# A change to a kernel

A Trainium2 kernel in raw Bass. Each change is traced through the code before it is run; then its result is given, and at the end why.

## The inputs

From the reference program:

~~~python
D_MODEL = 1024
BATCH = 1
SEQ = 512
DEPTH = 1
GRID_W = 64
CTX_LEN = 256
N_HEADS_NA = 8
HEAD_DIM_NA = 64
WIN_H = 8
WIN_W = 16
NA_QCOLS = 16
NA_KCOLS = 32
N_HEADS_MLA = 8
MLA_Q_RANK = 768
MLA_KV_RANK = 256
MLA_NOPE_DIM = 64
MLA_ROPE_DIM = 32
MLA_V_DIM = 64
D_FF = 2816
ROPE_BASE = 10000.0
RMS_EPS = 1e-6
ATTN_QBLOCK = 128
N_MOD = 9
HALF_STEP = 0.5
NA_WIDTH = N_HEADS_NA * HEAD_DIM_NA
MLA_QK_DIM = MLA_NOPE_DIM + MLA_ROPE_DIM
IN_SPLITS = (NA_WIDTH, 2 * NA_WIDTH, 3 * NA_WIDTH, 3 * NA_WIDTH + MLA_Q_RANK,
             3 * NA_WIDTH + MLA_Q_RANK + MLA_KV_RANK,
             3 * NA_WIDTH + MLA_Q_RANK + MLA_KV_RANK + MLA_ROPE_DIM)
IN_COLS = IN_SPLITS[-1] + 2 * D_MODEL
PLE_DIM = 256
ML_HEADS = 4
ML_DQK = 128
ML_DV = 256
ML_CONV = 4
ML_CHUNK = 64
SW_Q_HEADS = 16
SW_KV_HEADS = 4
SW_HEAD_DIM = 64
SW_WINDOW = 128
D_FF_2 = 4 * D_MODEL
EPS = 1e-6
ML_QK_W = ML_HEADS * ML_DQK
ML_V_W = ML_HEADS * ML_DV
SW_Q_W = SW_Q_HEADS * SW_HEAD_DIM
def setup_inputs(seed=0):
    out = dict(first_inputs(seed))
    for name, value in second_inputs(seed + 1).items():
        if name != "x":
            out[name + "_2"] = value
    return out
def setup_inputs(seed=0):
    import zlib
    import numpy as np
    out = dict(_drawn_inputs(seed))
    spreads = {}
    factors = {'norm_g': 4.601,
     'b_gate': 3.954,
     'g_q_lora': 8.0,
     'g_kv_lora': 8.0,
     'rpb': 8.0,
     'mlstm_norm_g_2': 4.099,
     'sinks_2': 36.306,
     'norm_ple_g_2': 35.088}
    for name, (base, spread) in spreads.items():
        noise = np.random.default_rng([zlib.crc32(name.encode()), seed]).standard_normal(out[name].shape)
        drawn = base * np.exp(spread * noise) if base else spread * noise
        out[name] = jnp.asarray(drawn.astype(out[name].dtype))
    for name, factor in factors.items():
        out[name] = (out[name] * factor).astype(out[name].dtype)
    return out
~~~

## The kernel

This version passes the check below. Parts that the changes do not touch are left out, as marked.

~~~python
from contextlib import ExitStack
import numpy as np
import concourse.bass as bass
from concourse import mybir
F32 = mybir.dt.float32
ALU = mybir.AluOpType
ACT = mybir.ActivationFunctionType
AX = mybir.AxisListType
P = 128
D = 1024
KC = D // P
S = 512
CTX = 256
T = S + CTX
EPS = 1e-6
NEG = -1e30
N_MOD = 9
GRID_W, GRID_H = 64, 8
N_BLK, Q_COLS, K_COLS, WIN_W = 4, 16, 32, 16
K_START = [min(max(j * Q_COLS - WIN_W // 2, 0), GRID_W - K_COLS) for j in range(N_BLK)]
NA_HEADS, NA_D = 8, 64
ML_Q_RANK, ML_KV_RANK, NOPE, ROPE, V_D = 768, 256, 64, 32, 64
QK_D = NOPE + ROPE
QR, KVR = ML_Q_RANK // P, ML_KV_RANK // P
FF = 2816 // P
FF2 = 4 * D // P
RPB_H, RPB_W = 15, 31
BIAS_W = K_COLS + Q_COLS
X_HEADS, X_DK, X_DV = 4, 128, 256
SW_HEADS, SW_KV, SW_D, SW_W = 16, 4, 64, 128
# ... lines 31 to 37 stand in the diff
    ("if_m", 1, KC * 36), ("o_m", 4, UNIT), ("merge2", 16, UNIT), ("out2", 4, UNIT), ("up3", 16, UNIT),
    ("down3", 16, UNIT), ("ple", 8, 10 * P),
]
BASE, _n = {}, 0
for _name, _count, _floats in UNITS:
    BASE[_name] = _n
# ... lines 44 to 51 left out
PARAM, N_PARAM = _places([("b_ada", 2 * N_MOD * KC), ("norm_g", 2 * 6 * KC), ("b_gate", 2 * KC), ("g_q", QR),
                          ("g_kv", KVR), ("mix_g", KC), ("mlstm_g", KC), ("mlp_g", KC), ("ple_g", KC),
                          ("final_g", KC), ("conv", 4 * KC), ("sinks", SW_HEADS), ("b_if", 2), ("eps", 1)])
CONST, N_CONST = _places([("ident", P), ("ones", P), ("rot", QK_D), ("cos", S), ("sin", S), ("select", 4 * P),
                          ("na_mask", N_BLK * K_COLS), ("sw_mask", 2 * P), ("causal", P)])
LAT = [(0, S, 0)]
# ... lines 58 to 64 stand in the diff
        def sem(name):
            return ctx.enter_context(nc.semaphore(name))
        def view(t, at, a, b):
            return t[:, at:at + a * b].rearrange("p (a b) -> p a b", a=a)
        bank = ctx.enter_context(nc.psum_tensor("banks", [P, 8, 512], F32))
        x_t = sb("residual", KC * T)
        h_t = sb("normed", KC * T)
        big = sb("big", 20736)
        ring = sb("weight_ring", RING * UNIT)
        sq_t = sb("scratch_a", 2 * T)
        tmp_t = sb("scratch_b", 2 * T)
        rs = sb("rstd", T)
        prm = sb("params_sb", N_PARAM)
        cst = sb("consts_sb", N_CONST)
        bias_t = sb("rpb_rows", NA_HEADS * GRID_H * BIAS_W)
# ... lines 80 to 87 stand in the diff
        X = view(x_t, 0, KC, T)
        H = view(h_t, 0, KC, T)
        SQ = view(sq_t, 0, 2, T)
        TMP = view(tmp_t, 0, 2, T)
        SQ5 = view(sq_t, 0, 3, S)
        TMP5 = view(tmp_t, 0, 3, S)
# ... lines 94 to 101 stand in the diff
            return cst[0:rows, CONST[name] + i:CONST[name] + i + n]
        ident, ones = con("ident", 0, P), con("ones", 0, P)
        eps = par("eps")
        HID = view(big, 0, FF, T)
        QA = view(big, 0, 4, S)
        KA = view(big, 2048, 4, T)
        VA = view(big, 5120, 4, N_BLK * 256 + CTX)
        CQ = view(big, 10240, QR, S)
        CKV = view(big, 13312, KVR, T)
        KR = big[:, 14848:14848 + T]
# ... lines 112 to 121 left out
        QS = view(big, 8192, 8, S)
        KS = view(big, 12288, SW_KV, S)
        VS = view(big, 14336, 4, 256)
        YA = view(big, 15360, 8, S)
        MR2 = view(big, 0, KC, S)
        ROWS = view(big, 12288, 6, S)
        ACOL = big[:, 19456:19456 + 16].rearrange("p (c h) -> p c h", c=4)
# ... lines 129 to 142 stand in the diff
        n0 = st("norm_0", "sq", "sq_used", "root", "scaled", "ready")
        na, nb = (st(f"norm_{n}", "y_root", "xnew", "sq", "sq_used", "root", "scaled", "ready") for n in ("a", "b"))
        nmix = st("norm_mix", "y_root", "xnew", "sq", "sq_used", "root", "ready")
        nmlp, nple, nfin = stages(3, "norm_late", "xnew", "sq", "sq_used", "root", "ready")
        proj = st("proj", "done", "act", "dve")
        vt = st("vt", "done", "act", "dve")
# ... lines 149 to 163 left out
        def q_blocks(b):
            dst = QA[:, b, :].rearrange("p (j r c) -> p r j c", j=N_BLK, r=GRID_H)
# ... lines 166 to 171 left out
        def slot(n, at=0, k=UNIT):
            base = (n % RING) * UNIT + at
            return ring[:, base:base + k]
        def rounds(eng, lo, hi, body):
            with eng.Fori(lo, hi) as i:
                body(i)
        @block.sync
        def _(sp):
            def load(n, i, floats):
                if n + (0 if isinstance(i, int) else RING) >= RING:
                    sp.wait_ge(unit_begun, i * RING + (n - RING + 2))
                src = weights[n + RING * i] if isinstance(i, int) else \
                    weights[bass.ds(i * RING + n, 1)].rearrange("o p f -> p (o f)")
# ... lines 185 to 196 stand in the diff
            sp.dma_start(out.rearrange("(k p) t -> p k t", p=P), H[:, :, 0:S]).then_inc(stored, 16)
            sp.wait_ge(stored, 16)
        @block.tensor
        def _(pe):
            def begin(n, i=0):
                pe.wait_ge(landed[n % RING], i * 16 + 16 * (n // RING + 1))
            def mm(o, w, r, start, stop, first=False):
                ins = nc.tensor.matmul(o, w, r, start=start, stop=stop)
                if first:
                    ins.then_inc(unit_begun, 1)
                return ins
            def sum_squares(g, k, parts, banks, count=KC):
                pe.wait_ge(g["sq"], g["base"] + k + 1)
                for (a, b, _), n in zip(parts, banks):
                    last = nc.tensor.matmul(bank[:, n, 0:b - a], ones, SQ[:, k % 2, a:b],
                                            start=(k == 0), stop=(k == count - 1))
                return last
# ... lines 214 to 227 stand in the diff
                        if first and w == 0:
                            pe.wait_ge(ready, len(parts) * (k + 1))
                        for a, b, c in parts:
                            o = bank[:, 3 * s + w, 0:S] if c == 0 else bank[:, 3 * s + 2, w * CTX:(w + 1) * CTX]
                            last = mm(o, slot(n, (w * KC + k) * P, P), H[:, k, a:b], k == 0, k == KC - 1,
                                      w == 0 and k == 0 and c == 0)
                last.then_inc(g["done"], 1)
            def out_chunks(g, free, n, i, o0, tiles, rhs, parts, per_unit, sums=None, peel=False):
                unit = -1
                for j in range(2):
# ... lines 238 to 248 left out
                    last.then_inc(g["done"], 1)
# ... lines 250 to 267 left out
            def merged(g, name, per_branch, branch_a, branch_b):
                for o in range(KC):
# ... lines 270 to 280 left out
                    last.then_inc(g["done"], 1)
            def attention(g, units, exps, scores, pieces, values, s_sets, t_banks, o_banks, per_out):
# ... lines 283 to 286 left out
                for i in range(units + 3):
# ... lines 288 to 291 left out
                    if 2 <= i < units + 2:
                        u = i - 2
                        pe.wait_ge(g["norm"], u + 1)
# ... lines 295 to 302 left out
                    if i >= 3:
                        u = i - 3
                        pe.wait_ge(g["tc"], upto[u + 1])
# ... lines 306 to 342 stand in the diff
                s = b % 3
                parts = LAT if b < 4 or 12 <= b < 18 else BOTH
                if b % 2 == 0:
                    begin(n)
# ... lines 347 to 349 left out
                for k in range(KC):
                    if b == 0:
                        pe.wait_ge(na["ready"], 2 * (k + 1))
# ... lines 353 to 356 left out
                last.then_inc(proj["done"], 1)
            pe.wait_ge(proj["act"], 11)
            pe.wait_ge(proj["dve"], 10)
            for v in range(10):
# ... lines 361 to 364 left out
                last.then_inc(vt["done"], 1)
# ... lines 366 to 459 left out
                      mla_values, 2, (4, 5), 2, 4)
            pe.wait_ge(amla["oc"], NA_HEADS)
            merged(mrg1, "merge1", 4, QA, OM)
# ... lines 463 to 479 stand in the diff
                n = BASE["qk_m"] + b // 2
                if b % 2 == 0:
                    begin(n)
                if b >= 4:
                    pe.wait_ge(conv["mixed"], b - 3)
                for k in range(KC):
                    if b == 0:
                        pe.wait_ge(nmix["ready"], k + 1)
# ... lines 488 to 491 left out
            for b in range(20):
# ... lines 493 to 507 left out
                last.then_inc(prj2["done"], 1)
# ... lines 509 to 515 left out
            def sw_scores(u):
                pair, blk = u // 4, u % 4
# ... lines 518 to 528 left out
            def sw_values(u):
                pair, blk = u // 4, u % 4
# ... lines 531 to 547 left out
            pe.wait_ge(gate["ready"], 1)
# ... lines 549 to 574 left out
            pe.wait_ge(ml["root"], X_HEADS)
            for b in range(8):
# ... lines 577 to 584 left out
                last.then_inc(og["done"], 1)
# ... lines 586 to 589 left out
            def up3_round(i, first=False):
                for j in range(8):
# ... lines 592 to 596 left out
                    for k in range(KC):
                        if first and j == 0:
                            pe.wait_ge(nmlp["ready"], nmlp["base"] + k + 1)
                        last = mm(bank[:, j % 4, :], slot(n, ((j % 2) * KC + k) * P, P), H[:, k, 0:S], k == 0,
                                  k == KC - 1, j % 2 == 0 and k == 0)
                    last.then_inc(up3["done"], 1)
            up3_round(0, True)
# ... lines 604 to 609 stand in the diff
                begin(n)
                if o >= 2:
                    pe.wait_ge(ple["free"], o - 1)
                for k in range(KC):
                    if o == 0:
                        pe.wait_ge(nple["ready"], nple["base"] + k + 1)
                    mm(bank[:, 2 * s, :], slot(n, k * P, P), H[:, k, 0:S], k == 0, k == KC - 1, k == 0)
                for k in range(2):
                    last = mm(bank[:, 2 * s + 1, :], slot(n, (KC + k) * P, P), PE2[:, k, :], k == 0, k == 1)
                last.then_inc(ple["done"], 1)
                if o >= 1:
                    sum_squares(nfin, o - 1, LAT, (6,)).then_inc(nfin["sq_used"], 1)
            sum_squares(nfin, KC - 1, LAT, (6,)).then_inc(nfin["sq_used"], 1)
# ... lines 623 to 635 stand in the diff
                        act.wait_ge(g["xnew"], g["base"] + per_chunk * (k + 1))
                    if k >= 2:
                        act.wait_ge(g["sq_used"], g["base"] + k - 1)
                    A(SQ[:, k % 2, 0:width], X[:, k, 0:width], ACT.Square).then_inc(g["sq"], 1)
            def root(g, parts, banks, signal, features):
                for (a, b, _), n in zip(parts, banks):
                    A(rs[:, a:b], bank[:, n, 0:b - a], ACT.Sqrt, bias=eps, scale=1.0 / features).then_inc(signal, 1)
            def norm(g, parts, shift):
                act.wait_ge(g["sq_used"], g["base"] + KC)
                root(g, parts, (6, 5), g["root"], D)
                if shift is not None:
# ... lines 647 to 652 stand in the diff
                act.wait_ge(prev["sq_used"], prev["base"] + KC)
                root(g, parts, (4, 5), g["y_root"], D)
                norm_squares(g, parts[-1][1], len(parts))
            def swiglu(g, f, j, parts, peeled):
                act.wait_ge(g["done"], f + 1)
                if not peeled:
                    act.wait_ge(g["free"], f - 1)
                A(TMP[:, j, 0:S], bank[:, 3 * j, :], ACT.Silu).then_inc(g["act"], 1)
                if len(parts) == 2:
                    A(TMP[:, j, S:T], bank[:, 3 * j + 2, 0:CTX], ACT.Silu).then_inc(g["act"], 1)
            def down_out(g, o, j, parts, peeled):
                act.wait_ge(g["done"], o + (g["base"] + 1))
# ... lines 665 to 669 left out
                for a, b, c in parts:
                    dst = H[:, o, a:b] if isinstance(o, int) else \
# ... lines 672 to 674 left out
            def down(g, parts):
                def body(i, peeled=False):
                    for j in range(2):
                        down_out(g, 2 * i + j, j, parts, peeled)
                body(0, True)
                rounds(act, 1, KC // 2, body)
            def merge_gates(g, bias):
                for o in range(KC):
                    s = o % 2
                    act.wait_ge(g["done"], g["base"] + o + 1)
                    if o >= 2:
                        act.wait_ge(g["free"], g["base"] + o - 1)
                    for q, dst in ((0, SQ5), (1, TMP5)):
                        b = par("b_gate", q * KC + o) if bias else 0.0
                        A(dst[:, s, :], bank[:, 4 * s + q, :], ACT.Sigmoid, bias=b).then_inc(g["gate"], 1)
            def attention(g, units, exp_rows, pieces, turned_to, t_banks):
# ... lines 691 to 693 left out
                for i in range(units + 2):
# ... lines 695 to 699 left out
                    if i >= 2:
                        u = i - 2
                        if u >= 2:
                            act.wait_ge(g["pv"], u - 1)
                        for q, width in enumerate(pieces(u)):
                            n = upto[u] + q
                            act.wait_ge(g["t"], n + 1)
# ... lines 707 to 713 stand in the diff
                for j in range(2):
                    swiglu(up1, 2 * i + j, j, BOTH, peeled)
            up1_act(0, True)
            rounds(act, 1, FF // 2, up1_act)
# ... lines 718 to 724 stand in the diff
                s = b % 3
                if b < 4:
                    return [q_blocks(b)]
                if 8 <= b < 12:
# ... lines 729 to 731 left out
                dst = KR[0:m, :] if b == 20 else (KA if b < 8 else CKV)[:, b % 4 if b < 12 else b - 18, :]
                return [(dst[:, 0:S], bank[0:m, 2 * s, :]), (dst[:, S:T], bank[0:m, 2 * s + 1, 0:CTX])]
            for b in range(0, 21, 2):
                act.wait_ge(proj["done"], b + 1)
# ... lines 736 to 739 left out
            for v in range(0, 10, 2):
                act.wait_ge(vt["done"], v + 1)
# ... lines 742 to 757 left out
            A(TMP[:, 0, 0:S], bank[:, 0, :], ACT.Sqrt, bias=eps, scale=1.0 / ML_Q_RANK).then_inc(lora["root"], 1)
            act.wait_ge(lora["sq_used"], QR + KVR)
            A(rs[:, 0:S], bank[:, 1, :], ACT.Sqrt, bias=eps, scale=1.0 / ML_KV_RANK).then_inc(lora["root"], 1)
            A(rs[:, S:T], bank[:, 2, 0:CTX], ACT.Sqrt, bias=eps, scale=1.0 / ML_KV_RANK).then_inc(lora["root"], 1)
# ... lines 762 to 765 left out
            for h in range(NA_HEADS):
                act.wait_ge(gen["k"], h + 1)
                A(KM[0:NOPE, h, 0:S], bank[0:NOPE, 2 * (h % 2), :], ACT.Copy)
                A(KM[0:NOPE, h, S:T], bank[0:NOPE, 2 * (h % 2) + 1, 0:CTX], ACT.Copy).then_inc(gen["kc"], 1)
            def mla_exp(u):
                s = u % 2
                A(PM[:, u % 3, :], bank[:, 2 * s:2 * s + 2, :].rearrange("p a b -> p (a b)")[:, 0:T], ACT.Exp,
                  bias=stat_col(u, 0), accum_out=stat_col(u, 2)).then_inc(amla["exp"], 1)
# ... lines 774 to 786 left out
            act.wait_ge(up2["free"], FF)
# ... lines 788 to 790 left out
            for b in range(8):
                act.wait_ge(conv["mixed"], b + 1)
                A(QK[:, b, :], TMP5[:, b % 2, :], ACT.Silu).then_inc(conv["ready"], 1)
            for b in range(0, 20, 2):
                act.wait_ge(prj2["done"], b + 1)
# ... lines 796 to 808 left out
            def sw_exp(u):
                s, lo = u % 3, (P if u % 4 == 0 else 0)
                for e in range(2):
                    A(SQ5[:, s, e * 256 + lo:(e + 1) * 256], bank[:, 2 * s + e, lo:256], ACT.Exp,
                      bias=stat_col(u, e), accum_out=stat_col(u, 2 + e)).then_inc(asw["exp"], 1)
# ... lines 814 to 820 left out
            for h in range(X_HEADS):
# ... lines 822 to 825 left out
                for c in range(4):
# ... lines 827 to 831 left out
                    A(SQ5[:, c % 2, 0:P], SQ5[:, c % 2, 0:P], ACT.Exp, bias=ACOL[:, c, h:h + 1]).then_inc(ml["e"], 1)
# ... lines 833 to 835 left out
                A(TMP5[:, 2, :], bank[:, 6, :], ACT.Abs).then_inc(ml["acc"], 1)
# ... lines 837 to 840 left out
                A(rs[:, 0:S], bank[:, 7, :], ACT.Sqrt, bias=eps, scale=1.0 / X_DV).then_inc(ml["root"], 1)
                act.wait_ge(ml["head"], h + 1)
            for b in range(8):
                act.wait_ge(og["done"], b + 1)
# ... lines 845 to 852 left out
            def up3_act(i, peeled=False):
                for j in range(8):
                    act.wait_ge(up3["done"], 8 * i + j + 1)
                    dst = HID2[:, 8 * i + j, :] if isinstance(i, int) else \
                        HID2[:, bass.ds(8 * i + j, 1), :].rearrange("p o t -> p (o t)")
                    A(dst, bank[:, j % 4, :], ACT.Relu).then_inc(up3["act"], 1)
# ... lines 859 to 861 left out
            for o in range(KC + 1):
                if o < KC:
                    act.wait_ge(ple["done"], o + 1)
# ... lines 865 to 867 left out
                if o >= 1:
# ... lines 869 to 872 left out
                    A(SQ[:, k % 2, 0:S], X[:, k, 0:S], ACT.Square).then_inc(nfin["sq"], 1)
            norm(nfin, LAT, None)
        @block.vector
        def _(dve):
            V = nc.vector
            chain = [0]
            def link(ins):
                chain[0] += 1
                ins.then_inc(dve_c, 1)
                dve.wait_ge(dve_c, chain[0])
            def mark(ins):
                chain[0] += 1
                ins.then_inc(dve_c, 1)
                return chain[0]
            def norm(g, parts, scale, shifted):
                dve.wait_ge(g["root"], g["turn"] + len(parts))
                width = parts[-1][1]
                link(V.reciprocal(rs[:, 0:width], rs[:, 0:width]))
                for k in range(KC):
                    for a, b, col in parts:
                        V.scalar_tensor_tensor(H[:, k, a:b], X[:, k, a:b], scale(k, col), rs[:, a:b], ALU.mult,
                                               ALU.mult).then_inc(g["scaled"] if shifted else g["ready"], 1)
            def post_norm(g, parts, gate_row):
# ... lines 896 to 899 left out
                for k in range(KC + 1):
# ... lines 901 to 907 left out
                    if k >= 1:
                        for a, b, col in parts:
                            dve.wait_ge(dve_c, marks[k - 1, col])
                            V.tensor_tensor(X[:, k - 1, a:b], X[:, k - 1, a:b], TMP[:, (k - 1) % 2, a:b],
                                            ALU.add).then_inc(g["xnew"], 1)
            def modulated(row):
                return lambda k, col: COEF[:, row, k, col:col + 1]
            def plain(name):
                return lambda k, col: par(name, k)
            def mods_of(i):
                return MODS[:, i * KC:(i + 1) * KC, :]
            def norm_g(i):
                return par("norm_g", i * 2 * KC, 2 * KC).rearrange("p (k c) -> p k c", c=2)
            def scale_coef(row, m, g):
# ... lines 922 to 934 stand in the diff
                        HID[:, bass.ds(f, 1), a:b].rearrange("p o t -> p (o t)")
                n = len(parts)
                dve.wait_ge(g["act"], n * f + 1)
                if n == 2:
                    V.tensor_tensor(hid(0, S), TMP[:, j, 0:S], bank[:, 3 * j + 1, :], ALU.mult)
                    dve.wait_ge(g["act"], n * f + 2)
                    V.tensor_tensor(hid(S, T), TMP[:, j, S:T], bank[:, 3 * j + 2, CTX:2 * CTX],
                                    ALU.mult).then_inc(g["free"], 1)
                else:
                    V.tensor_tensor(hid(0, S), TMP[:, j, 0:S], bank[:, 3 * j + 1, :], ALU.mult).then_inc(g["free"], 1)
            def residual_add(g, done, o, j):
                dve.wait_ge(done, o + (g["base"] + 1))
                x = X[:, o, 0:S] if isinstance(o, int) else X[:, bass.ds(o, 1), 0:S].rearrange("p o t -> p (o t)")
                V.tensor_tensor(x, x, bank[:, 2 * j, :], ALU.add).then_inc(g["xnew"], 1)
            def residual_adds(g, done):
                def body(i):
                    for j in range(2):
                        residual_add(g, done, 2 * i + j, j)
                rounds(dve, 0, KC // 2, body)
            def merge(g, dst):
                for o in range(KC):
# ... lines 956 to 960 left out
                    V.tensor_tensor(dst[:, o, :], SQ5[:, s, :], TMP5[:, s, :], ALU.add).then_inc(g["free"], 1)
            def stat_col(u, i, n=1):
                return stat[:, 16 * (u % 4) + i:16 * (u % 4) + i + n]
            def attention(g, units, maxima, normalise, per_out, take):
                for i in range(units + 4):
# ... lines 966 to 969 left out
                    if i < units:
                        dve.wait_ge(g["s"], i + 1)
                        maxima(i)
# ... lines 973 to 1000 stand in the diff
                s = b % 3
                if b < 4:
                    dst, src = q_blocks(b)
                    V.tensor_scalar(dst, src, NA_D ** -0.5, None, ALU.mult).then_inc(proj["dve"], 1)
                elif 8 <= b < 12:
                    for dst, src in v_blocks(b):
                        ins = V.tensor_copy(dst, src)
                    ins.then_inc(proj["dve"], 1)
                elif 12 <= b < 18:
                    V.tensor_copy(CQ[:, b - 12, :], bank[:, 2 * s, :]).then_inc(proj["dve"], 1)
                else:
                    dst = (KA if b < 8 else CKV)[:, b % 4 if b < 12 else b - 18, :]
                    mark(V.tensor_copy(dst[:, 0:S], bank[:, 2 * s, :]))
                    V.tensor_copy(dst[:, S:T], bank[:, 2 * s + 1, 0:CTX]).then_inc(proj["dve"], 1)
            for v in range(1, 10, 2):
                dve.wait_ge(vt["done"], v + 1)
                V.tensor_copy(VN[:, v, :], bank[:, v % 4, :]).then_inc(vt["dve"], 1)
            def na_maxima(u):
                dve.wait_ge(ana["bias"], u + 1)
                ins = V.tensor_tensor(bank[:, NA_S[u % 3], 0:256], bank[:, NA_S[u % 3], 0:256],
                                      bm_t[:, 256 * (u % 2):256 * (u % 2) + 256], ALU.add)
                ins.then_inc(ana["biased"], 1)
                dve.wait_ge(ana["biased"], u + 1)
                V.tensor_reduce(stat_col(u, 0), bank[:, NA_S[u % 3], :], AX.X, ALU.max, negate=True).then_inc(ana["max"], 1)
            def plain_normalise(g, rows, width):
                def run(u):
                    dve.wait_ge(g["exp"], u + 1)
                    link(V.reciprocal(stat_col(u, 3), stat_col(u, 2)))
                    V.tensor_scalar(rows[:, u % 3, 0:width], rows[:, u % 3, 0:width], stat_col(u, 3), None,
                                    ALU.mult).then_inc(g["norm"], 1)
                return run
            def na_take(h):
                e = NA_D * (h % 2)
                dst = QA[e:e + NA_D, h // 2, :].rearrange("p (r j c) -> p j r c", r=GRID_H, j=N_BLK)
# ... lines 1035 to 1038 left out
            dve.wait_ge(lora["root"], 1)
# ... lines 1040 to 1043 left out
            dve.wait_ge(lora["root"], 3)
# ... lines 1045 to 1059 left out
            for h in range(NA_HEADS):
# ... lines 1061 to 1064 left out
                V.tensor_tensor(QM[0:QK_D, h, :], QM[0:QK_D, h, :], TMP5[0:QK_D, h % 2, :],
                                ALU.add).then_inc(gen["q_roped"], 1)
# ... lines 1067 to 1069 left out
            def mla_maxima(u):
                s = u % 2
                V.tensor_reduce(stat_col(u, 0), bank[:, 2 * s:2 * s + 2, :].rearrange("p a b -> p (a b)")[:, 0:T],
                                AX.X, ALU.max, negate=True).then_inc(amla["max"], 1)
# ... lines 1074 to 1088 left out
            for b in range(8):
# ... lines 1090 to 1092 left out
                acc = TMP5[:, b % 2, :]
                link(V.tensor_scalar(acc, bank[:, b % 4, :], par("conv", 4 * b + 3), None, ALU.mult))
                for back in range(1, 4):
                    ins = V.scalar_tensor_tensor(acc[:, back:S], bank[:, b % 4, 0:S - back],
# ... lines 1097 to 1100 left out
            for b in range(1, 20, 2):
# ... lines 1102 to 1108 left out
                elif b == 17:
                    for q in range(4):
                        ins = V.tensor_copy(KS[64 * (q // 2):64 * (q // 2) + 64, 2 + q % 2, :],
# ... lines 1112 to 1120 left out
            V.tensor_scalar(YA[0:4, 1, :], bank[32:36, 6, :], prm[32:36, PARAM["b_if"] + 1:PARAM["b_if"] + 2],
                            None, ALU.add).then_inc(gate["lf"], 1)
            def sw_maxima(u):
                s, pair, lo = u % 3, u // 4, (P if u % 4 == 0 else 0)
# ... lines 1125 to 1132 left out
            def sw_normalise(u):
# ... lines 1134 to 1137 left out
                for e in range(2):
                    p = SQ5[:, u % 3, e * 256 + lo:(e + 1) * 256]
                    ins = V.tensor_scalar(p, p, stat_col(u, 10 + e), None, ALU.mult)
                    if e == 0:
                        mark(ins)
                ins.then_inc(asw["norm"], 1)
# ... lines 1144 to 1153 left out
            V.tensor_tensor(ROWS[0:4, 4, :], ROWS[0:4, 3, :], ROWS[0:4, 5, :], ALU.add).then_inc(gate["rows"], 1)
            dve.wait_ge(gate["cols"], 1)
            V.tensor_copy(ACOL, bank[:, 7, 0:16].rearrange("p (c h) -> p c h", c=4)).then_inc(gate["ready"], 1)
            for h in range(X_HEADS):
                dve.wait_ge(ml["minus_m"], h + 1)
                for c in range(5):
                    if c < 4:
# ... lines 1161 to 1164 left out
                        V.tensor_tensor(SQ5[:, c % 2, 0:P], rs[:, c * P:(c + 1) * P], con("causal", 0, P),
                                        ALU.add).then_inc(ml["diag"], 1)
                    if c >= 1:
# ... lines 1168 to 1172 left out
                        V.scalar_tensor_tensor(TMP5[:, d % 2, 0:S - d * P], bank[:, 2 + d % 2, 0:S - d * P],
                                               X_DK ** -0.5, SQ5[:, d % 2, 0:S - d * P], ALU.mult,
                                               ALU.mult).then_inc(ml["w"], 1)
                dve.wait_ge(ml["floor"], h + 1)
                dve.wait_ge(ml["acc"], h + 1)
# ... lines 1178 to 1180 left out
                V.tensor_tensor(YA[:, 2 * h + 1, :], bank[:, 5, :], SQ5[:, 2, :], ALU.mult).then_inc(ml["num"], 1)
                dve.wait_ge(ml["root"], h + 1)
                link(V.reciprocal(rs[:, 0:S], rs[:, 0:S]))
                for v in range(2):
                    ins = V.scalar_tensor_tensor(YA[:, 2 * h + v, :], YA[:, 2 * h + v, :], par("mlstm_g", 2 * h + v),
# ... lines 1186 to 1188 left out
                ins.then_inc(ml["head"], 1)
            for b in range(8):
# ... lines 1191 to 1193 left out
                V.tensor_tensor(YA[:, b, :], YA[:, b, :], TMP5[:, b % 2, :], ALU.mult).then_inc(og["free"], 1)
# ... lines 1195 to 1197 left out
            def up3_dve(i):
                for j in range(8):
                    dve.wait_ge(up3["act"], 8 * i + j + 1)
                    h = HID2[:, bass.ds(8 * i + j, 1), :].rearrange("p o t -> p (o t)")
                    V.scalar_tensor_tensor(h, bank[:, j % 4, :], 0.0, h, ALU.max, ALU.mult).then_inc(up3["free"], 1)
# ... lines 1203 to 1205 left out
            for o in range(KC):
                s = o % 2
                dve.wait_ge(ple["gate"], o + 1)
                V.tensor_tensor(TMP5[:, s, :], TMP5[:, s, :], bank[:, 2 * s + 1, :], ALU.mult).then_inc(ple["free"], 1)
                dve.wait_ge(ple["free"], o + 1)
                V.tensor_tensor(X[:, o, 0:S], X[:, o, 0:S], TMP5[:, s, :], ALU.add).then_inc(nfin["xnew"], 1)
# ... lines 1212 to 1217 stand in the diff
                h, j = u // N_BLK, u % N_BLK
                if u >= 2:
                    pool.wait_ge(ana["biased"], u - 1)
                at = K_START[j] - Q_COLS * j + Q_COLS
                nc.gpsimd.tensor_tensor(bm_t[:, 256 * (u % 2):256 * (u % 2) + 256].rearrange("p (a k) -> p a k", a=8),
                                        BIAS[:, h, :, at:at + K_COLS], con("na_mask", j * K_COLS, K_COLS).unsqueeze(1)
                                        .to_broadcast([P, GRID_H, K_COLS]), ALU.add).then_inc(ana["bias"], 1)
def _tiles(w, cols=P):
    k, n = w.shape
    return w.reshape(k // P, P, n // cols, cols).transpose(2, 1, 0, 3)
def _cols(v):
    return v.reshape(-1, P).T
def _weights(i):
    out = np.zeros((N_UNITS, P, UNIT), np.float32)
    def put(name, units):
        units = units.reshape(units.shape[0], P, -1)
        out[BASE[name]:BASE[name] + len(units), :, 0:units.shape[2]] = units
# ... lines 1235 to 1245 stand in the diff
    w_in = i["w_in"][0]
    put("proj", paired(w_in[:, 0:2560]))
    put("kr", _tiles(np.concatenate([np.zeros((D, NOPE), np.float32), w_in[:, 2560:2592]], 1), QK_D))
    uq = _tiles(i["w_uq"][0], QK_D)
    put("uq", uq.reshape(4, 2, P, -1).transpose(0, 2, 1, 3))
    ukv = i["w_ukv"][0].reshape(ML_KV_RANK, NA_HEADS, 2, 64)
# ... lines 1252 to 1259 left out
    put("up2", np.stack([_tiles(i["ffn2_w1"][0]), _tiles(i["ffn2_w3"][0])], 2).reshape(FF, P, -1))
# ... lines 1261 to 1278 left out
    def put(name, a):
        p[0:a.shape[0], PARAM[name]:PARAM[name] + a.shape[1]] = a
# ... lines 1281 to 1296 left out
def _consts():
    c = np.zeros((P, N_CONST), np.float32)
    def put(name, a):
        c[0:a.shape[0], CONST[name]:CONST[name] + a.shape[1]] = a
# ... lines 1301 to 1322 left out
    for j in range(N_BLK):
        start = np.clip(j * Q_COLS + q - WIN_W // 2, 0, GRID_W - WIN_W)
        col = K_START[j] + k
# ... lines 1326 to 1331 left out
def _rpb_rows(rpb):
# ... lines 1333 to 1338 left out
    return out.reshape(P, -1)
def kernel(**inputs):
    import concourse.bacc as _bacc
    from concourse.bass_utils import run_bass_kernel_spmd as _run
    i = {k: np.asarray(v) for k, v in inputs.items()}
    nc = _bacc.Bacc("TRN2", target_bir_lowering=False, num_devices=1)
# ... lines 1345 to 1351 stand in the diff
        "rpb": _rpb_rows(i["rpb"][0]),
        "pT": np.ascontiguousarray(i["p_2"][0, 0].T.reshape(2, P, S).transpose(1, 0, 2)),
# ... lines 1354 to 1359 stand in the diff
~~~

## The check

Each version is built for the chip and then run in the instruction-level simulator with its race detector on. The run must end, and the outputs must be finite and agree with the reference within bounds. A version can fail by a data race, a semaphore race, a deadlock, NaN or inf, wrong values, a read of memory that it has not written, or a refusal by the build. The simulator fills memory that was never written with NaN and refuses most reads of bytes that still belong to an earlier tile.

## Change 1, to the kernel above

~~~diff
--- before.py
+++ after.py
@@ -31,7 +31,7 @@
 RING = 4
 UNIT = 16 * P
 UNITS = [
-    ("ada_head", 8, UNIT), ("up1_ada", 2 * FF, UNIT), ("down1", 16, 11 * P), ("ada_tail", 6, UNIT),
+    ("up1", FF, UNIT), ("down1", 16, 11 * P),
     ("proj", 10, UNIT), ("kr", 1, KC * QK_D), ("uq", 4, 2 * QR * QK_D), ("ukv_k", 1, NA_HEADS * KVR * NOPE),
     ("ukv_v", 1, KVR * 512), ("merge1", 16, 12 * P), ("out1", 4, UNIT), ("up2", FF, UNIT), ("down2", 16, 11 * P),
     ("qk_m", 4, UNIT), ("v_m", 4, UNIT), ("q_sw", 4, UNIT), ("k_sw", 1, UNIT), ("v_sw", 1, UNIT),
@@ -58,7 +58,7 @@
 BOTH = [(0, S, 0), (S, T, 1)]
 NA_S = (0, 1, 6)
 SCALE1, SCALE2, SCALE3, GATE1, GATE2, GATE3 = range(6)
-def build(nc, xT, cT, params, consts, weights, rpb, pT, out):
+def build(nc, xT, cB, w_ada, params, consts, weights, rpb, pT, out):
     with ExitStack() as ctx:
         def sb(name, n):
             return ctx.enter_context(nc.sbuf_tensor(name, [P, n], F32))
@@ -80,8 +80,7 @@
         BIAS = bias_t[:, :].rearrange("p (h a w) -> p h a w", h=NA_HEADS, a=GRID_H)
         mods_t = sb("mods", 2 * N_MOD * KC)
         coef_t = sb("coefs", 6 * KC * 2)
-        cvec = sb("cvec", KC * 2)
-        cs = sb("silu_c", KC * 2)
+        ada_acc = sb("ada_acc", 8)
         stat = sb("stat", 64)
         bm_t = sb("bias_mask", 2 * 256)
         p_sb = sb("p_embed", 2 * S)
@@ -94,8 +93,9 @@
         MODS = mods_t[:, :].rearrange("p (m c) -> p m c", c=2)
         COEF = coef_t[:, :].rearrange("p (g k c) -> p g k c", g=6, c=2)
         PE2 = view(p_sb, 0, 2, S)
-        CVEC = cvec[:, :].rearrange("p (k c) -> p k c", c=2)
-        CS = cs[:, :].rearrange("p (k c) -> p k c", c=2)
+        CS = view(bias_t, 0, 2, D)
+        ADA_HEAD = view(big, 0, 2 * KC, D)
+        ADA_PAIR = view(big, FF * T, 2, D)
         def par(name, i=0, n=1, rows=P):
             return prm[0:rows, PARAM[name] + i:PARAM[name] + i + n]
         def con(name, i, n, rows=P):
@@ -129,14 +129,15 @@
         landed = [sem(f"weights_landed_{i}") for i in range(RING)]
         unit_begun = sem("unit_begun")
         inputs_landed, rpb_landed, stored = sem("inputs_landed"), sem("rpb_landed"), sem("output_stored")
-        N_LOADS = 6
+        N_LOADS = 5
         dve_c = sem("dve_chain")
         def stages(count, name, *signals):
             shared = {s: sem(f"{name}_{s}") for s in signals}
             return [dict(shared, base=i * KC, turn=i) for i in range(count)]
         def st(name, *signals):
             return stages(1, name, *signals)[0]
-        ada = st("ada", "silu", "done", "got", "tail", "tail_got")
+        ada = st("ada", "silu", "scale_landed", "shift_landed", "pair_landed", "done", "got")
+        p_landed = sem("p_landed")
         up1, up2, up3 = (st(f"up{i}", "done", "act", "free") for i in (1, 2, 3))
         down1, out1, down2 = stages(3, "sublayer", "done", "free", "sq", "sq_used")
         out2, down3 = stages(2, "add", "done")
@@ -185,12 +186,15 @@
                 sp.dma_start(slot(n, 0, floats), src[:, 0:floats]).then_inc(landed[n % RING], 16)
             for name, count, floats in UNITS:
                 n, whole = BASE[name], 0
-                if n >= RING and count // RING >= 2:
+                if count // RING >= 2:
                     whole = count // RING
+                    first = 1 if n < RING else 0
+                    for j in range(RING * first):
+                        load(n + j, 0, floats)
                     def body(i):
                         for j in range(RING):
                             load(n + j, i, floats)
-                    rounds(sp, 0, whole, body)
+                    rounds(sp, first, whole, body)
                 for j in range(whole * RING, count):
                     load(n + j, 0, floats)
             sp.wait_ge(nfin["ready"], 3 * KC)
@@ -214,14 +218,7 @@
             def norm_sums(g, parts):
                 for k in range(KC):
                     sum_squares(g, k, parts, (6, 5)).then_inc(g["sq_used"], 1)
-            def ada_unit(n, i, b, signal):
-                begin(n, i)
-                for q in range(2):
-                    for k in range(KC):
-                        last = mm(bank[:, b, 2 * q:2 * q + 2], slot(n, (q * KC + k) * P, P), CS[:, k, :],
-                                  k == 0, k == KC - 1, q == 0 and k == 0)
-                last.then_inc(signal, 1)
-            def swiglu_up(g, n, i, f, s, parts, ready, first):
+            def swiglu_up(g, n, i, s, parts, ready, first):
                 begin(n, i)
                 for w in range(2):
                     for k in range(KC):
@@ -306,37 +303,20 @@
                         if u % per_out == 0 and u // per_out >= o_banks:
                             pe.wait_ge(g["oc"], u // per_out - o_banks + 1)
                         values(u).then_inc(g["pv"], 1)
+            def up_rounds(g, name, parts, ready):
+                def body(i, first=False, count=RING, f0=0):
+                    for j in range(count):
+                        if not (first and j < 2):
+                            pe.wait_ge(g["free"], RING * i + (f0 + j - 1))
+                        swiglu_up(g, BASE[name] + f0 + j, i, j % 2, parts, ready, first and j == 0)
+                body(0, first=True)
+                rounds(pe, 1, FF // RING, body)
+                body(0, count=FF % RING, f0=FF // RING * RING)
+                pe.wait_ge(g["free"], FF)
             pe.wait_ge(inputs_landed, 16 * N_LOADS)
-            pe.wait_ge(ada["silu"], 1)
-            for u in range(8):
-                if u >= 2:
-                    pe.wait_ge(ada["got"], u - 1)
-                ada_unit(BASE["ada_head"] + u, 0, u % 2, ada["done"])
-                if u == 3:
-                    norm_sums(n0, BOTH)
-            pe.wait_ge(ada["got"], 8)
-            def up1_round(i, first=False):
-                for j in range(2):
-                    n = BASE["up1_ada"] + 2 * j
-                    if not first:
-                        pe.wait_ge(up1["free"], 2 * i + (j - 1))
-                    swiglu_up(up1, n, i, 2 * i + j, j, BOTH, n0["ready"], first and j == 0)
-                    if not first:
-                        pe.wait_ge(ada["got"], 2 * i + (8 + j - 1))
-                    ada_unit(n + 1, i, 6 + j, ada["done"])
-            up1_round(0, True)
-            rounds(pe, 1, FF // 2, up1_round)
-            pe.wait_ge(up1["free"], FF)
+            norm_sums(n0, BOTH)
+            up_rounds(up1, "up1", BOTH, n0["ready"])
             out_projection(down1, down1["free"], "down1", FF, HID, BOTH, 11, (down1, (4, 5)))
-            pe.wait_ge(ada["got"], 8 + FF)
-            for u in range(6):
-                n = BASE["ada_tail"] + u
-                begin(n)
-                for q in range(2):
-                    for k in range(KC):
-                        last = mm(bank[:, 7, 4 * u + 2 * q:4 * u + 2 * q + 2], slot(n, (q * KC + k) * P, P),
-                                  CS[:, k, :], k == 0, k == KC - 1, q == 0 and k == 0)
-            last.then_inc(ada["tail"], 1)
             norm_sums(na, BOTH)
             for b in range(21):
                 n = BASE["proj"] + b // 2
@@ -463,17 +443,7 @@
             pe.wait_ge(mrg1["free"], KC)
             out_projection(out1, out1["free"], "out1", KC, MR1, LAT, 16, (out1, (4, 5)))
             norm_sums(nb, LAT)
-            def up2_round(i, first=False, n=BASE["up2"], count=RING):
-                for j in range(count):
-                    if not (first and j < 2):
-                        pe.wait_ge(up2["free"], RING * i + (j - 1))
-                    swiglu_up(up2, n + j, i, None, j % 2, LAT, nb["ready"], first and j == 0)
-            up2_round(0, True)
-            rounds(pe, 1, FF // RING, up2_round)
-            for f in range(FF // RING * RING, FF):
-                pe.wait_ge(up2["free"], f - 1)
-                swiglu_up(up2, BASE["up2"] + f, 0, None, f % 2, LAT, None, False)
-            pe.wait_ge(up2["free"], FF)
+            up_rounds(up2, "up2", LAT, nb["ready"])
             out_projection(down2, down2["free"], "down2", FF, HID, LAT, 11, (down2, (4, 5)))
             norm_sums(nmix, LAT)
             for b in range(8):
@@ -604,6 +574,7 @@
             rounds(pe, 1, FF2 // 8, up3_round)
             pe.wait_ge(up3["free"], FF2)
             out_projection(down3, nple["xnew"], "down3", FF2, HID2, LAT, 16, (nple, (6,)))
+            pe.wait_ge(p_landed, 16)
             for o in range(KC):
                 n = BASE["ple"] + o
                 s = o % 2
@@ -623,13 +594,11 @@
         @block.scalar
         def _(act):
             A = nc.scalar.activation
-            act.dma_start(CVEC, cT).then_inc(inputs_landed, 16)
+            act.dma_start(CS, cB).then_inc(inputs_landed, 16)
             act.dma_start(prm[:, :], params).then_inc(inputs_landed, 16)
             act.dma_start(X[:, 0:4, :], xT[:, 0:4, :]).then_inc(inputs_landed, 16)
             act.dma_start(X[:, 4:8, :], xT[:, 4:8, :]).then_inc(inputs_landed, 16)
             act.dma_start(cst[:, :], consts).then_inc(inputs_landed, 16)
-            act.dma_start(PE2, pT).then_inc(inputs_landed, 16)
-            act.dma_start(bias_t[:, :], rpb).then_inc(rpb_landed, 16)
             def norm_squares(g, width, per_chunk):
                 for k in range(KC):
                     if per_chunk:
@@ -647,6 +616,8 @@
                     for k in range(KC):
                         for c, (a, b, col) in enumerate(parts):
                             act.wait_ge(g["scaled"], len(parts) * k + c + 1)
+                            if shift == 0:
+                                act.wait_ge(ada["got"], k + 2)
                             A(H[:, k, a:b], H[:, k, a:b], ACT.Identity,
                               bias=MODS[:, shift * KC + k, col:col + 1]).then_inc(g["ready"], 1)
             def post_norm(g, prev, parts):
@@ -707,7 +678,7 @@
                             A(turned_to(u, q, width), bank[:, t_banks[n % len(t_banks)], 0:width],
                               ACT.Copy).then_inc(g["tc"], 1)
             act.wait_ge(inputs_landed, 16 * N_LOADS)
-            A(cs[:, :], cvec[:, :], ACT.Silu).then_inc(ada["silu"], 1)
+            A(CS, CS, ACT.Silu).then_inc(ada["silu"], 1)
             norm_squares(n0, T, 0)
             norm(n0, BOTH, 0)
             def up1_act(i, peeled=False):
@@ -718,7 +689,6 @@
             act.wait_ge(up1["free"], FF)
             down(down1, BOTH)
             post_norm(na, down1, BOTH)
-            act.wait_ge(ada["tail_got"], 1)
             norm(na, BOTH, 3)
             def proj_out(b):
                 m = QK_D if b == 20 else P
@@ -922,13 +892,25 @@
                 return V.scalar_tensor_tensor(COEF[:, row, :, :], mods_of(m), 1.0, norm_g(g), ALU.add, ALU.mult)
             def gate_coef(row, m, weight, g):
                 return V.scalar_tensor_tensor(COEF[:, row, :, :], mods_of(m), weight, norm_g(g), ALU.mult, ALU.mult)
-            def ada_out(u, b):
-                dve.wait_ge(ada["done"], u + 1)
-                if isinstance(u, int):
-                    dst, bias = mods_t[:, 4 * u:4 * u + 4], par("b_ada", 4 * u, 4)
+            def ada_products(m, w, acc):
+                for c in range(2):
+                    if not (isinstance(m, int) and m + c == 0):
+                        dve.wait_ge(ada["done"], m * 2 + c)
+                    V.tensor_tensor_reduce(p_sb[:, :], w, CS[:, c, :], 1.0, 0.0, ALU.mult, ALU.add,
+                                           acc[:, c:c + 1]).then_inc(ada["done"], 1)
+            def ada_add(m, n, acc):
+                if isinstance(m, int):
+                    dst, bias = mods_t[:, m:m + n], par("b_ada", m, n)
                 else:
-                    dst, bias = mods_t[:, bass.ds(4 * u, 4)], prm[:, bass.ds(4 * u + PARAM["b_ada"], 4)]
-                return V.tensor_tensor(dst, bank[:, b, 0:4], bias, ALU.add).then_inc(ada["got"], 1)
+                    dst, bias = mods_t[:, bass.ds(m, n)], prm[:, bass.ds(m + PARAM["b_ada"], n)]
+                V.tensor_tensor(dst, acc, bias, ALU.add).then_inc(ada["got"], 1)
+            def ada_pair(t, s):
+                dve.wait_ge(ada["pair_landed"], t * 16 + 16)
+                dve.wait_ge(ada["got"], t + KC)
+                for q in range(2):
+                    ada_products(t * 2 + (2 * KC + q), ADA_PAIR[:, q, :], ada_acc[:, 4 * s + 2 * q:4 * s + 2 * q + 2])
+                dve.wait_ge(ada["done"], t * 4 + (4 * KC + 4))
+                ada_add(t * 4 + 4 * KC, 4, ada_acc[:, 4 * s:4 * s + 4])
             def product(g, f, j, parts):
                 def hid(a, b):
                     return HID[:, f, a:b] if isinstance(f, int) else \
@@ -973,28 +955,39 @@
                     if 1 <= i <= units:
                         normalise(i - 1)
             dve.wait_ge(inputs_landed, 16 * N_LOADS)
-            for u in range(8):
-                ada_out(u, u % 2)
-            dve.wait_ge(ada["got"], 8)
+            dve.wait_ge(ada["silu"], 1)
+            dve.wait_ge(ada["scale_landed"], 16)
+            for k in range(KC):
+                ada_products(k, ADA_HEAD[:, KC + k, :], mods_t[:, 2 * (KC + k):2 * (KC + k) + 2])
+            dve.wait_ge(ada["done"], 2 * KC)
+            ada_add(2 * KC, 2 * KC, mods_t[:, 2 * KC:4 * KC])
+            dve.wait_ge(ada["got"], 1)
             link(scale_coef(SCALE1, 1, 0))
-            norm(n0, BOTH, modulated(SCALE1), True)
+            dve.wait_ge(n0["root"], 2)
+            link(V.reciprocal(rs[:, :], rs[:, :]))
+            dve.wait_ge(ada["shift_landed"], 16)
+            for k in range(KC):
+                ada_products(KC + k, ADA_HEAD[:, k, :], mods_t[:, 2 * k:2 * k + 2])
+                dve.wait_ge(ada["done"], 2 * (KC + k) + 2)
+                ada_add(2 * k, 2, mods_t[:, 2 * k:2 * k + 2])
+                for a, b, col in BOTH:
+                    V.scalar_tensor_tensor(H[:, k, a:b], X[:, k, a:b], COEF[:, SCALE1, k, col:col + 1], rs[:, a:b],
+                                           ALU.mult, ALU.mult).then_inc(n0["scaled"], 1)
             def up1_dve(i):
                 for j in range(2):
                     product(up1, 2 * i + j, j, BOTH)
-                    ada_out(2 * i + (8 + j), 6 + j)
+                    ada_pair(2 * i + j, j)
             rounds(dve, 0, FF // 2, up1_dve)
-            dve.wait_ge(ada["got"], 8 + FF)
+            for t in range(FF, 28):
+                ada_pair(t, t % 2)
+            dve.wait_ge(ada["got"], 1 + KC + 28)
             mark(gate_coef(GATE1, 2, 0.5, 1))
             mark(scale_coef(SCALE2, 4, 2))
-            link(gate_coef(GATE2, 5, 1.0, 3))
+            mark(gate_coef(GATE2, 5, 1.0, 3))
+            mark(scale_coef(SCALE3, 7, 4))
+            link(gate_coef(GATE3, 8, 0.5, 5))
             dve.wait_ge(down1["free"], KC)
             post_norm(na, BOTH, GATE1)
-            dve.wait_ge(ada["tail"], 1)
-            V.tensor_tensor(mods_t[:, 4 * 30:4 * 36], bank[:, 7, 0:24], par("b_ada", 120, 24),
-                            ALU.add).then_inc(ada["tail_got"], 1)
-            dve.wait_ge(ada["tail_got"], 1)
-            mark(scale_coef(SCALE3, 7, 4))
-            link(gate_coef(GATE3, 8, 0.5, 5))
             norm(na, BOTH, modulated(SCALE2), True)
             for b in range(1, 21, 2):
                 dve.wait_ge(proj["done"], b + 1)
@@ -1212,6 +1205,16 @@
             norm(nfin, LAT, plain("final_g"), False)
         @block.gpsimd
         def _(pool):
+            pool.dma_start(ADA_HEAD[:, KC:2 * KC, :], w_ada[:, KC:2 * KC, :]).then_inc(ada["scale_landed"], 16)
+            pool.dma_start(ADA_HEAD[:, 0:KC, :], w_ada[:, 0:KC, :]).then_inc(ada["shift_landed"], 16)
+            pool.dma_start(ADA_PAIR, w_ada[:, 2 * KC:2 * KC + 2, :]).then_inc(ada["pair_landed"], 16)
+            def pair(t):
+                pool.wait_ge(ada["done"], t * 4 + 4 * KC)
+                pool.dma_start(ADA_PAIR, w_ada[:, bass.ds(t * 2 + 2 * KC, 2), :]).then_inc(ada["pair_landed"], 16)
+            rounds(pool, 1, 28, pair)
+            pool.wait_ge(ada["done"], 2 * N_MOD * KC)
+            pool.dma_start(bias_t[:, :], rpb).then_inc(rpb_landed, 16)
+            pool.dma_start(PE2, pT).then_inc(p_landed, 16)
             pool.wait_ge(inputs_landed, 16 * N_LOADS)
             pool.wait_ge(rpb_landed, 16)
             for u in range(NA_HEADS * N_BLK):
@@ -1235,11 +1238,7 @@
     def paired(w):
         t = _tiles(w).reshape(w.shape[1] // P, P, -1)
         return t.reshape(-1, 2, P, t.shape[2]).transpose(0, 2, 1, 3)
-    ada = paired(i["w_ada"][0]).reshape(36, P, -1)
-    put("ada_head", ada[:8])
-    up = np.stack([_tiles(i["ffn1_w1"][0]), _tiles(i["ffn1_w3"][0])], 2).reshape(FF, P, -1)
-    put("up1_ada", np.stack([up, ada[8:8 + FF]], 1).reshape(2 * FF, P, -1))
-    put("ada_tail", ada[8 + FF:])
+    put("up1", np.stack([_tiles(i["ffn1_w1"][0]), _tiles(i["ffn1_w3"][0])], 2).reshape(FF, P, -1))
     def down(w):
         return _tiles(w).reshape(KC, P, 2, -1).transpose(0, 2, 1, 3).reshape(2 * KC, P, -1)
     put("down1", down(i["ffn1_w2"][0]))
@@ -1345,7 +1344,8 @@
     tokens = np.concatenate([i["x"][0], i["ctx"][0]], 0)
     arrays = {
         "xT": np.ascontiguousarray(tokens.T.reshape(KC, P, T).transpose(1, 0, 2)),
-        "cT": np.ascontiguousarray(np.stack([_cols(i["c"][0]), _cols(i["c_ctx"])], 2)),
+        "cB": np.ascontiguousarray(np.broadcast_to(np.stack([i["c"][0], i["c_ctx"]]), (P, 2, D))),
+        "w_ada": np.ascontiguousarray(i["w_ada"][0].T.reshape(N_MOD * KC, P, D).transpose(1, 0, 2)),
         "params": _params(i),
         "consts": _consts(),
         "weights": _weights(i),
@@ -1354,6 +1354,6 @@
     }
     aps = {n: nc.dram_tensor(n, a.shape, F32, kind="ExternalInput").ap() for n, a in arrays.items()}
     out = nc.dram_tensor("out", (D, S), F32, kind="ExternalOutput").ap()
-    build(nc, aps["xT"], aps["cT"], aps["params"], aps["consts"], aps["weights"], aps["rpb"], aps["pT"], out)
+    build(nc, aps["xT"], aps["cB"], aps["w_ada"], aps["params"], aps["consts"], aps["weights"], aps["rpb"], aps["pT"], out)
     r = _run(nc, [arrays], core_ids=[0])
     return np.ascontiguousarray(r.results[0]["out"].T)[None]
~~~

### Trace

1. The diff in order.
- UNITS: "up1" (22 units) replaces "ada_head", "up1_ada" and "ada_tail".
- Build arguments: cB and w_ada in, cT out.
- SBUF: cvec and cs leave; ada_acc (8 floats) arrives.
- Views: CS on bias_t, ADA_HEAD and ADA_PAIR on big.
- Semaphores: N_LOADS becomes 5; ada gets scale_landed, shift_landed, pair_landed; p_landed is new.
- Sync: a peeled first ring round.
- PE: the ada matmuls go, swiglu_up loses f, up_rounds serves up1 and up2, and a p_landed wait appears.
- ACT: loads, an in-place Silu, a got wait for shift 0, tail_got removed.
- DVE: modulations by tensor_tensor_reduce through p_sb into mods_t or ada_acc.
- Pool: w_ada, rpb and pT DMAs.
- Host: packing.

2. Geometry of big. FF = 22 and T = 768, so HID covers floats 0..16896. ADA_HEAD is 16*1024 = 16384 floats from 0. ADA_PAIR is 16896..18944, below 20736, and clear of HID. CS takes 2048 of bias_t's 8*8*48 = 3072. The product scratch `p_sb[:, :]` is 1024 wide, matching D. SBUF shrinks by 24 floats a partition.

3. Weight loads. For up1, n = 0, whole = 5, first = 1. Units 0..3 load without a wait. Trip i=1, j=0 waits unit_begun >= 4+(0-4+2) = 2: unit 1 has begun, so unit 0's matmuls are complete, since TensorE completes matmuls in program order. i=4, j=3 loads unit 19 and waits 17. Units 20 and 21 wait 18 and 19. For down1, n = 22 and first = 0, so its loop starts at 0 as before. `begin` for unit 4i+j waits landed[j] >= 16i+16, and for unit 20 landed[0] >= 96, its sixth load. One `unit_begun` increment comes per unit through `w == 0 and k == 0 and c == 0`. These counts match.

4. up_rounds. First body: j=2 waits free >= 1, j=3 waits 2. Trip i=1, j=0 waits 3 before unit 4, which needs units 0..2 freed: unit 2 shares its banks. Trip i=4, j=3 waits 18 for unit 19. The tail has f0=20 and waits 19 and 20. Every unit f from 2 on waits f-1, so f-2 is freed, and `s` = f%2 in each case. The seven arguments fit the new signature, and no printed line in swiglu_up uses f. up2 gets the same arithmetic.

5. Can unit 1's bank 5 collide with the norm's bank 5? norm_sums(n0) fills banks 6 and 5; ACT root reads them. Unit 0 first waits n0["ready"] up to 16, and ready follows root in ACT's stream and through DVE's `dve.wait_ge(n0["root"], 2)`. Bank 5 is finished with by then.

6. Inputs. inputs_landed now has cB, params, two X halves and consts: five, 80 expected. Each user waits for the full total, so mixing DMAs on it is sound. ACT waits it before `A(CS, CS, ACT.Silu)`; DVE waits ada["silu"] before reading CS.

7. Head products. ada_products(k) for k=0..7 waits done >= 2k+c (none at 0) and increments once, so p_sb rewrites are serialised. Then done >= 16 precedes ada_add(16, 16), the scale chunks 8..15, columns 16..31, matching mods_of(1). got = 1 is waited before scale_coef. The Vector DRAIN alone would not protect a same-engine read of a fresh result, as the Trainium skill's VectorE page states; here the semaphore does it.

8. Shift products. For k=0, waits are done >= 16 and 17, then 18 before ada_add(0,2), making got 2. ACT asks `k + 2` = 2. For k=7 the last done wait is 32, got becomes 9, and ACT asks 9. n0["scaled"] gets two increments per k. Could ACT and DVE wait on each other? DVE needs n0["root"], which ACT gives after PE's sums and before its scaled waits, so no cycle.

9. Overwriting ADA_HEAD by HID. product(0) writes floats 0..768 after done >= 32 was waited by the same DVE stream, so all head reads are complete. Both head DMAs were waited by scale_landed and shift_landed, each with one DMA.

10. Pair loop. For t=0: pair_landed >= 16, got >= 8 (9 present). m = 16: done waits are 32, 33, 34, 35; then 36, and columns 32..35. For t=11: pair_landed >= 192, done starts at 76, add waits 80, columns 76..79. For t=27: pair_landed >= 448, done 140 to 144, chunks 70 and 71, columns 140..143. Slot reuse: pair t needs add t-2, after which got = 9+(t-1) = t+8, exactly `t + KC`. The final wait 1+8+28 = 37 equals the total.

11. Pool's refill. Pair t waits done >= 4t+32, exactly all reads of pair t-1; t=1 waits 36. The next DMA is issued only after DVE has waited the full preceding landing, so two transfers never share pair_landed in flight. The loop covers 1..27 and its last slice is 70..71 of 72.

12. CS and p_sb reuse. rpb and pT are issued after done >= 2*9*8 = 144, the total count, so every CS read and p_sb write is finished. Pool waits rpb_landed before BIAS. PE waits `p_landed, 16` before PE2. Both old consumers keep a wait, PE's under the new name.

13. Removed tail_got. ACT's norm(na, BOTH, 3) reads MODS without its own wait for got. It first waits g["scaled"], and DVE issues those instructions after waiting got 37, so the values are written. The SCALE3 and GATE3 coefficients also follow that wait; four mark increments and a link leave the chain waited in full.

14. Does DVE's tail of pairs 22..27 stall down1? PE and ACT need only up1["free"] = 22 from DVE there, already given; pool depends only on done. Later use of floats 16896 and up by projections follows na["ready"], hence got 37. The left-out lines of out_projection use no new name as far as printed calls show.

15. Values. w_ada.T reshaped to (72, P, D) puts output column 128m+p at partition p; the row dot silu(c) gives the modulation. cB stacks c then c_ctx, matching column order. The stack assumes c_ctx is one-dimensional, which the printed inputs do not show. b_ada columns 2m+c align with mods_t.

16. Operands. tensor_tensor_reduce reads two SBUF inputs both starting at partition 0, writes SBUF and a [P,1] accumulator. Its argument order is not stated by the Trainium skill; the given order (scale 1.0, start 0.0, multiply, add, accumulator) is coherent. Pool DMAs touch DRAM and SBUF only.

17. Weighing. No printed count or region fails. The riskiest new access is the ADA_PAIR refill against DVE's reads, closed by `pool.wait_ge(ada["done"], t * 4 + 4 * KC)`. What remains is the signature of the reduction and the shape of c_ctx. The forecast is a pass.

Verdict before the run: it passes the check (chance of passing: 87 in 100).

### Result

The version passed the check.

## Why change 1 passed

A near version failed with a data race:

~~~text
RaceCondition: Single-core race (core 0)
WRITE(p_embed) without proper synchronization with prior op WRITE(p_embed) which is DVE instruction #1, but this WRITE is only synchronized with DVE instructions through #0.
Prior Instruction I-6914 : DVE TENSOR_TENSOR_REDUCE wait:S[ada_scale_landed]>=16 out=[dt.float32@p_embed_set:[[1024, 128], [1, 1024]], dt.float32@mods_set+16:[[144, 128], [1, 1]]] in=[dt.float32@big_set+8192:[[20736, 128], [1, 1024]], dt.float32@rpb_rows_set:[[3072, 128], [1, 1024]], 0, 1] isa_opcode=174 verify=True op_name=TENSOR_TENSOR_REDUCE rd1_en=True subdim=0 shape=CustomDveShape.TTSS imm2=0.0 row=1 perf_max=0 stateful=False 
[cut]
~~~

From that version to this one:

~~~diff
--- before.py
+++ after.py
@@ -893,9 +893,10 @@
             def gate_coef(row, m, weight, g):
                 return V.scalar_tensor_tensor(COEF[:, row, :, :], mods_of(m), weight, norm_g(g), ALU.mult, ALU.mult)
-            def ada_products(w, acc):
+            def ada_products(m, w, acc):
                 for c in range(2):
-                    ins = V.tensor_tensor_reduce(p_sb[:, :] if c == 0 else w, w, CS[:, c, :], 1.0, 0.0, ALU.mult,
-                                                 ALU.add, acc[:, c:c + 1])
-                ins.then_inc(ada["done"], 1)
+                    if not (isinstance(m, int) and m + c == 0):
+                        dve.wait_ge(ada["done"], m * 2 + c)
+                    V.tensor_tensor_reduce(p_sb[:, :], w, CS[:, c, :], 1.0, 0.0, ALU.mult, ALU.add,
+                                           acc[:, c:c + 1]).then_inc(ada["done"], 1)
             def ada_add(m, n, acc):
                 if isinstance(m, int):
@@ -908,6 +909,6 @@
                 dve.wait_ge(ada["got"], t + KC)
                 for q in range(2):
-                    ada_products(ADA_PAIR[:, q, :], ada_acc[:, 4 * s + 2 * q:4 * s + 2 * q + 2])
-                dve.wait_ge(ada["done"], t * 2 + (2 * KC + 2))
+                    ada_products(t * 2 + (2 * KC + q), ADA_PAIR[:, q, :], ada_acc[:, 4 * s + 2 * q:4 * s + 2 * q + 2])
+                dve.wait_ge(ada["done"], t * 4 + (4 * KC + 4))
                 ada_add(t * 4 + 4 * KC, 4, ada_acc[:, 4 * s:4 * s + 4])
             def product(g, f, j, parts):
@@ -958,6 +959,6 @@
             dve.wait_ge(ada["scale_landed"], 16)
             for k in range(KC):
-                ada_products(ADA_HEAD[:, KC + k, :], mods_t[:, 2 * (KC + k):2 * (KC + k) + 2])
-            dve.wait_ge(ada["done"], KC)
+                ada_products(k, ADA_HEAD[:, KC + k, :], mods_t[:, 2 * (KC + k):2 * (KC + k) + 2])
+            dve.wait_ge(ada["done"], 2 * KC)
             ada_add(2 * KC, 2 * KC, mods_t[:, 2 * KC:4 * KC])
             dve.wait_ge(ada["got"], 1)
@@ -967,6 +968,6 @@
             dve.wait_ge(ada["shift_landed"], 16)
             for k in range(KC):
-                ada_products(ADA_HEAD[:, k, :], mods_t[:, 2 * k:2 * k + 2])
-                dve.wait_ge(ada["done"], KC + k + 1)
+                ada_products(KC + k, ADA_HEAD[:, k, :], mods_t[:, 2 * k:2 * k + 2])
+                dve.wait_ge(ada["done"], 2 * (KC + k) + 2)
                 ada_add(2 * k, 2, mods_t[:, 2 * k:2 * k + 2])
                 for a, b, col in BOTH:
@@ -1209,8 +1210,8 @@
             pool.dma_start(ADA_PAIR, w_ada[:, 2 * KC:2 * KC + 2, :]).then_inc(ada["pair_landed"], 16)
             def pair(t):
-                pool.wait_ge(ada["done"], t * 2 + 2 * KC)
+                pool.wait_ge(ada["done"], t * 4 + 4 * KC)
                 pool.dma_start(ADA_PAIR, w_ada[:, bass.ds(t * 2 + 2 * KC, 2), :]).then_inc(ada["pair_landed"], 16)
             rounds(pool, 1, 28, pair)
-            pool.wait_ge(ada["done"], 72)
+            pool.wait_ge(ada["done"], 2 * N_MOD * KC)
             pool.dma_start(bias_t[:, :], rpb).then_inc(rpb_landed, 16)
             pool.dma_start(PE2, pT).then_inc(p_landed, 16)
~~~

The easiest place to break was the discarded product output: all 144 reductions write the same `p_sb[:, :]`. DVE queue order does not satisfy the checker for two such writes. That rule comes from the message. `dve.wait_ge(ada["done"], m * 2 + c)`, paired with `.then_inc(ada["done"], 1)` on every product, makes each write wait for the one before it: 1 before the second, 15 before the sixteenth, 143 before the last.

The near version put the increment only on the second product of a chunk and had no wait inside `ada_products`. Its message names the prior write as the reduction reading `big_set+8192` into `mods_set+16`, which is k = 0, c = 0. The later instruction is cut off. It is likely k = 1, c = 0, the next one to choose `p_sb[:, :] if c == 0`. The message says that write was synchronized with DVE only through #0, while the earlier write is #1.

With two increments per chunk every dependent count doubles, and the counts agree: 16 after the scale chunks, 32 after the shift chunks, `t * 4 + 4 * KC` before each pair refill, `t * 4 + (4 * KC + 4)` before each pair's add, and 144 before `rpb` and `pT` overwrite `bias_t` and `PE2`.

The trace in hindsight. The forecast was right. Step 7 decided it: the waits "done >= 2k+c (none at 0)" keep the `p_sb` rewrites serialised, and steps 8 and 10 carry the same count to 144. Step 17 ranked the `ADA_PAIR` refill as riskiest, while the near version broke on `p_sb`. The result settles, for the build and simulator, the two doubts left open: the argument order of `tensor_tensor_reduce` in step 16 and the shape of `c_ctx` in step 15. Step 14 on later use of `big` rested partly on left-out lines. Chip behaviour was not run.

To carry over. When a loop of same-engine reductions gains a shared throwaway output, check that each write is ordered by a semaphore after the previous one, then recount every wait on that semaphore, including those on other engines.
